# A change to a kernel

A Trainium2 kernel in Tile. Each change is traced through the code before it is run; then its result is given, and at the end why.

## The inputs

From the reference program:

~~~python
D_MODEL = 1024
BATCH = 1
SEQ = 1024
DEPTH = 1
CHUNK = 64
Q_BLOCK = 128
SB_HEADS = 16
SB_HEAD_DIM = D_MODEL // SB_HEADS
SB_WIDTH = SB_HEADS * SB_HEAD_DIM
CONV_WIDTH = D_MODEL
CONV_K = 3
N_BRANCH = 2
FFN_HIDDEN = -(-8 * D_MODEL // (3 * 256)) * 256
IN_WIDTH = 3 * SB_WIDTH + 3 * CONV_WIDTH + N_BRANCH * D_MODEL
EPS = 1e-6
kernel_name = "stickbreak_shortconv_griffin_adaln_block"
_drawn_inputs = setup_inputs
def setup_inputs(seed: int = 0) -> dict:
    key = jax.random.key(seed)
    ks = jax.random.split(key, 18)
    f32 = jnp.float32
    def nrm(k, shape, fan_in):
        return jax.random.normal(k, shape, f32) * (fan_in ** -0.5)
    def gain(k, shape):
        return 1.0 + 0.02 * jax.random.normal(k, shape, f32)
    return {
        "x": jax.random.normal(ks[0], (BATCH, SEQ, D_MODEL), f32),
        "c": jax.random.normal(ks[1], (BATCH, D_MODEL), f32),
        "ada_w": nrm(ks[2], (DEPTH, D_MODEL, 6 * D_MODEL), D_MODEL),
        "ada_b": 0.02 * jax.random.normal(ks[3], (DEPTH, 6 * D_MODEL), f32),
        "ln1_g": gain(ks[4], (DEPTH, D_MODEL)),
        "w_in": nrm(ks[5], (DEPTH, D_MODEL, IN_WIDTH), D_MODEL),
        "q_norm_g": gain(ks[6], (DEPTH, SB_HEAD_DIM)),
        "k_norm_g": gain(ks[7], (DEPTH, SB_HEAD_DIM)),
        "conv_w": nrm(ks[8], (DEPTH, CONV_K, CONV_WIDTH), CONV_K),
        "w_branch_a": nrm(ks[9], (DEPTH, SB_WIDTH, D_MODEL), SB_WIDTH),
        "w_branch_b": nrm(ks[10], (DEPTH, CONV_WIDTH, D_MODEL), CONV_WIDTH),
        "w_out": nrm(ks[11], (DEPTH, D_MODEL, D_MODEL), D_MODEL),
        "ln2_g": gain(ks[12], (DEPTH, D_MODEL)),
        "w_ffn_gate": nrm(ks[13], (DEPTH, D_MODEL, FFN_HIDDEN), D_MODEL),
        "w_ffn_up": nrm(ks[14], (DEPTH, D_MODEL, FFN_HIDDEN), D_MODEL),
        "w_ffn_down": nrm(ks[15], (DEPTH, FFN_HIDDEN, D_MODEL), FFN_HIDDEN),
    }
def setup_inputs(seed=0):
    import zlib
    import numpy as np
    out = dict(_drawn_inputs(seed))
    spreads = {}
    factors = {'ln1_g': 2.738, 'q_norm_g': 8.0, 'k_norm_g': 8.0, 'ln2_g': 5.273}
    for name, (base, spread) in spreads.items():
        noise = np.random.default_rng([zlib.crc32(name.encode()), seed]).standard_normal(out[name].shape)
        drawn = base * np.exp(spread * noise) if base else spread * noise
        out[name] = __import__('jax').numpy.asarray(drawn.astype(out[name].dtype))
    for name, factor in factors.items():
        out[name] = (out[name] * factor).astype(out[name].dtype)
    return out
~~~

## The kernel

This version passes the check below. Parts that the changes do not touch are left out, as marked.

~~~python
from contextlib import ExitStack
import numpy as np
import concourse.bass as bass
import concourse.tile as tile
from concourse import mybir
from concourse.masks import make_identity
F32 = mybir.dt.float32
F32R = mybir.dt.float32r
AF = mybir.ActivationFunctionType
ALU = mybir.AluOpType
AX = mybir.AxisListType
PSUM = bass.MemoryType.PSUM
DRAM = bass.MemoryType.DRAM
P = 128
T = 1024
D = 1024
KT = D // P
H = 16
DH = 64
HID = 2816
SECS = (2, 4, 3, 5)
NH = HID // P
EPS = 1e-6
def block_kernel(tc, x, x_t, cols, ada_1, ada_2, ada_row, w_q, w_kv, w_v1, w_cg, w_a, w_b, w_o, w_g, w_u, w_d, out):
    nc = tc.nc
    st = ExitStack()
    const = st.enter_context(tc.tile_pool(name="const", bufs=1, reuse_waits="tile"))
    bigp = st.enter_context(tc.tile_pool(name="bigp", bufs=1, reuse_waits="tile"))
    drp = st.enter_context(tc.tile_pool(name="drp", bufs=1, space=DRAM))
    uid = [0]
    def nm(s):
        uid[0] += 1
        return f"{s}_{uid[0]}"
    def big():
        return bigp.tile([P, KT, 512], F32R, tag="big", bufs=4, name=nm("big"))
    wps = [None, 0]
    def open_w(name, n):
        es = ExitStack()
        wps[:] = [es.enter_context(tc.tile_pool(name=name, bufs=1, reuse_waits="tile")), n]
        return es
    def load_w(src):
        wp, bufs = wps
        raw = gw.tile([P, 1024], F32, tag="raw", bufs=GR, name=nm("raw"))
        nc.sync.dma_start(raw, src)
        hi = wp.tile([P, 1024], F32R, tag="whi", bufs=bufs, name=nm("whi"))
        lo = wp.tile([P, 1024], F32R, tag="wlo", bufs=bufs, name=nm("wlo"))
        nc.scalar.activation(hi, raw, AF.Copy)
        nc.vector.tensor_tensor(out=lo, in0=raw, in1=hi.bitcast(F32), op=ALU.subtract)
        return hi, lo
    d_q = [drp.tile([KT, P, T], F32, name=f"d_q{e}") for e in range(2)]
    d_k = [drp.tile([KT, P, T], F32, name=f"d_k{e}") for e in range(2)]
    d_v = [drp.tile([T + 1, n], F32, name=f"d_v{n}_{e}") for e, n in enumerate((512, 256, 256))]
    d_yb = [[drp.tile([P, KT, 512], F32, name=f"d_yb{e}{n}") for n in range(2)] for e in range(2)]
    d_ya = [drp.tile([P, KT, 512], F32, name=f"d_ya{n}") for n in range(2)]
    d_sga = drp.tile([KT, P, T], F32, name="d_sga")
    d_sgb = drp.tile([KT, P, T], F32, name="d_sgb")
    d_y = drp.tile([KT, P, T], F32, name="d_y")
    d_mb = drp.tile([KT, P, T], F32, name="d_mb")
    d_x1 = drp.tile([KT, P, T], F32, name="d_x1")
    d_t = {q: drp.tile([P, 2, 4, 512], F32, name=f"d_t{q}") for q in (6, 3, 5, 4)}
# ... lines 61 to 70 stand in the diff
    sel0 = const.tile([P, 30], F32, name="sel0")
    nc.vector.memset(sel0, 0.0)
    nc.vector.memset(sel0[:DH, 14:15], 1.0)
    nc.vector.memset(sel0[DH:, 15:16], 1.0)
    sel = const.tile([P, 30], F32R, name="sel")
    nc.scalar.activation(sel, sel0, AF.Copy)
    nhalf = const.tile([P, 8], F32, name="nhalf")
    nc.vector.memset(nhalf, -0.5)
    cst = const.tile([P, 98], F32, name="cst")
    nc.scalar.dma_start(cst, cols)
    ct, ln1, ln2 = cst[:, 0:8], cst[:, 8:16], cst[:, 16:24]
    acol = cst[:, 24:56].rearrange("p (m k) -> p m k", m=4)
    cw = cst[:, 56:80].rearrange("p (k t) -> p k t", k=8)
    qgc, kgc = cst[:, 80:81], cst[:, 81:82]
    gcol = cst[:, 82:98].rearrange("p (m k) -> p m k", m=2)
    nc.vector.tensor_scalar(out=qgc, in0=qgc, scalar1=0.125, scalar2=None, op0=ALU.mult)
    mod = const.tile([P, 4, 8], F32, name="mod")
    gmod = const.tile([P, 2, 8], F32, name="gmod")
    onec = const.tile([P, 1], F32, name="onec")
    nc.vector.memset(onec, 1.0)
# ... lines 91 to 96 stand in the diff
            r = pool.tile([P, 8], F32, tag="rs_r", bufs=3, name=nm("rs_r"))[:, :w]
# ... lines 98 to 107 stand in the diff
    def tt(eng, out, a, b, op):
        eng.tensor_tensor(out=out, in0=a, in1=b, op=op)
    psA = ExitStack()
    pps = psA.enter_context(tc.tile_pool(name="psA", bufs=1, space=PSUM, reuse_waits="tile"))
    def ps_pj():
        return pps.tile([P, 512], F32, tag="pj", bufs=6, name=nm("pj"))
    def ps_tr():
        return pps.tile([P, 512], F32, tag="tr", bufs=2, name=nm("tr"))
    md = ps_pj()
    GR, NG, GS, GS2 = 2, 2, 4, 3
    gws = ExitStack()
    gw = gws.enter_context(tc.tile_pool(name="wpl", bufs=1, reuse_waits="tile"))
    sw = open_w("wpa", 6)
    def in_order(i0):
        prev = {}
        for i in nc.cur_bb.bb.instructions[i0:]:
            if i.engine in prev:
                tc.add_manual_dep(i, prev[i.engine].name,
                                  mybir.DependencyInfo(mybir.DependencyClass.NoSync, mybir.DependencyReason.DATA),
                                  reason="in_order")
            prev[i.engine] = i
        return [prev[e] for e in prev if e in (nc.vector.engine, nc.scalar.engine)]
    sx = ExitStack()
    xp = sx.enter_context(tc.tile_pool(name="phx", bufs=1, side="right", reuse_waits="tile"))
    sa_ = ExitStack()
    adp = sa_.enter_context(tc.tile_pool(name="adp", bufs=1, side="right", reuse_waits="tile"))
    i0 = len(nc.cur_bb.bb.instructions)
    s1 = ExitStack()
    sp = s1.enter_context(tc.tile_pool(name="start", bufs=1, reuse_waits="tile"))
    xts = xp.tile([P, KT, T], F32, name="xts")
    def xt(k, n=None):
        ns = slice(0, T) if n is None else slice(n * 512, n * 512 + 512)
        return xts[:, k, ns]
    xqs = [bigp.tile([P, 4, D], F32, tag="big", bufs=4, name=nm("xq")) for n in range(2)]
    xq = [xqs[i // 4][:, i % 4, :] for i in range(8)]
    rs = sp.tile([P, T], F32, name="rs")
    cab = sp.tile([P, D], F32, name="cab")
    nc.scalar.dma_start(cab, ada_row[0:1, :].broadcast_to([P, D]))
    for i in range(8):
        nc.sync.dma_start(xq[i], x[i * P:(i + 1) * P, :])
    def load_x(k):
        nc.sync.dma_start(xt(k), x_t[k])
    wq = []
    MC0, MC = 3, 2
    ads = []
    def load_ada(e):
        ad = adp.tile([P, 2, D], F32, tag="ada", bufs=2, name=nm("ada")) if e % 3 < 2 else sp.tile(
            [P, 2, D], F32, tag="ada", bufs=1, name=nm("ada"))
        nc.sync.dma_start(ad, ada_1[e])
        ads.append(ad)
    def load_wq(qt):
        wp, bufs = wps
        raw = gw.tile([P, 1024], F32, tag="raw", bufs=GR, name=nm("raw"))
        nc.sync.dma_start(raw, w_kv[qt // 4, qt % 4])
        hi = wp.tile([P, 1024], F32R, tag="whi", bufs=bufs, name=nm("whi"))
        lo = wp.tile([P, 1024], F32R, tag="wlo", bufs=bufs, name=nm("wlo"))
        wraw.append(raw)
        wq.append((hi, lo))
    wraw = []
    def split_hi(k):
        cs = slice(k % 2 * 512, k % 2 * 512 + 512)
        nc.scalar.activation(wq[k // 2][0][:, cs], wraw[k // 2][:, cs], AF.Copy)
# ... lines 170 to 173 left out
    def split_w(q):
        hi, lo = wq[q]
        nc.scalar.activation(hi, wraw[q], AF.Copy)
# ... lines 177 to 186 left out
    a1 = const.tile([P, 8], F32, name="a1")
    def mod_sum(e):
# ... lines 189 to 192 left out
        nc.vector.tensor_tensor(out=mod[:, 0:2, e], in0=msum, in1=acol[:, 0:2, e], op=ALU.add)
        nc.vector.scalar_tensor_tensor(out=a1[:, e:e + 1], in0=mod[:, 1, e:e + 1], scalar=1.0,
# ... lines 195 to 199 left out
    for i in range(8):
# ... lines 201 to 205 left out
        if i % 4 == 3:
            rts.append(rstd_of(ss1[:, i - 3:i + 1], 1.0 / D, sp, 4, eng=nc.vector))
# ... lines 208 to 215 left out
        src = xt(k, *n)
        nc.vector.scalar_tensor_tensor(out=src, in0=src, scalar=a1[:, k:k + 1],
                                       in1=rsp[n[0]] if n else rs, op0=ALU.mult, op1=ALU.mult)
    def make_hi(k, n):
        src = xt(k, n)
        nc.scalar.activation(hh[n][:, k, :], src, AF.Identity, bias=mod[:, 0, k:k + 1])
    def make_lo(k, n):
        src = xt(k, n)
        nc.vector.scalar_tensor_tensor(out=hl[n][:, k, :], in0=src, scalar=mod[:, 0, k:k + 1],
                                       in1=hh[n][:, k, :].bitcast(F32), op0=ALU.add, op1=ALU.subtract)
    def mm_tok(ps, i, w, k0, k1, parts=(0, 1, 2)):
        n, t0 = i // 4, (i % 4) * P
        for k in range(k0, k1):
# ... lines 229 to 247 left out
    for n in range(2):
        nc.scalar.activation(rs[:, n * 512:(n + 1) * 512], rsp[n], AF.Copy)
# ... lines 250 to 256 left out
    def real(k, i0, i1):
        for parts in ((0,), (1,), (2,)):
            for i in range(i0, i1):
# ... lines 260 to 278 left out
    s1.close()
    sa_.close()
    s2 = ExitStack()
    ap = s2.enter_context(tc.tile_pool(name="pha", bufs=1, reuse_waits="tile"))
    s2b = ExitStack()
    mp = s2b.enter_context(tc.tile_pool(name="phm", bufs=1, side="right", reuse_waits="tile"))
    dsh = const.tile([P, 4], F32, name="dsh")
    def factors():
        tt(nc.vector, dsh, mod[:, 0, 4:8], mod[:, 0, 0:4], ALU.subtract)
        for j in range(4):
# ... lines 289 to 291 left out
            def parts(q, t):
                ts = mp.tile([P, 2, 512], F32R, tag="ts", bufs=3, name=nm("ts"))
                nc.scalar.activation(ts[:, 0], t, AF.Copy)
# ... lines 295 to 300 left out
            fac_of(b[0][0], mod[:, 0, j:j + 1], b[1][1], ALU.add)
            yield
            fac_of(b[1][0], mod[:, 0, 4 + j:5 + j], b[0][0], ALU.subtract)
# ... lines 304 to 311 left out
    def finish_k(ps, i, ch):
        sq = gw.tile([P, 512], F32, tag="wlo", bufs=GS, name=nm("qsq"))
        nc.scalar.activation(sq, ps, AF.Square)
        ss = ap.tile([P, 8], F32, tag="qss", bufs=3, name=nm("qss"))
        nc.vector.tensor_reduce(out=ss, in_=sq.rearrange("p (h d) -> p h d", d=DH), op=ALU.add, axis=AX.X)
# ... lines 317 to 332 left out
    def finish_v(ps, i):
# ... lines 334 to 336 left out
        else:
            nc.scalar.activation(vs, ps, AF.Copy)
# ... lines 339 to 348 left out
    ends = in_order(i0)
    for e in range(3):
        nc.scalar.dma_start(d_v[e][0:1], mk[0:1, :d_v[e].shape[1]])
    def more():
        with tc.issue_after(ends[0]), tc.issue_after(ends[1]):
            next(ml, None)
    for cc in (1, 2):
        w = wq[4:] if cc == 1 else [load_w(w_kv[cc, j]) for j in range(4)]
        for i in range(8):
# ... lines 358 to 361 left out
            tails.append(finish_k(ps, i, cc - 1))
# ... lines 363 to 370 left out
    ftx = ExitStack()
    ftp = ftx.enter_context(tc.tile_pool(name="phft", bufs=1, side="right", reuse_waits="tile"))
# ... lines 373 to 377 left out
    def g_raw(src):
        raw = gw.tile([P, 1024], F32, tag="raw", bufs=GR, name=nm("raw"))
        last_raw[0] = nc.sync.dma_start(raw, src)
        return raw
    last_raw = [None]
    split_at = [gw]
    def g_split(src):
        split_at.append(split_at.pop(0))
        hi, lo = (split_at[0].tile([P, 512], F32R, tag=t_, bufs=GS if split_at[0] is gw else GS2, name=nm(t_))
                  for t_ in ("whi", "wlo"))
        nc.scalar.activation(hi, src, AF.Copy)
# ... lines 389 to 391 left out
    def g_prod(w, q):
        ps = g_bank()
        half_prod(ps, w, *fac[q])
# ... lines 395 to 399 left out
    pre = {}
    def first_two(g):
        sec, j = gates[g]
        raw = g_raw(w_of(sec, j))
        return g_prod(g_split(raw[:, :512]), 0), g_prod(g_split(raw[:, 512:]), 1)
    for g in range(NG):
        pre[g] = first_two(g)
# ... lines 407 to 412 left out
    s2.close()
    sw.close()
    sg_ = ExitStack()
    gp = sg_.enter_context(tc.tile_pool(name="phg1", bufs=1, reuse_waits="tile"))
    split_at.append(gp)
# ... lines 418 to 423 left out
    def mods_later():
        csb, cab = g_big()[:, :D], gp.tile([P, D], F32, tag="tr", bufs=2, name=nm("cab"))
        nad = 0
        nc.scalar.dma_start(cab, ada_row[0:1, :].broadcast_to([P, D]))
# ... lines 428 to 430 left out
        for q, sec in enumerate(SECS):
            ms = gp.tile([P, 8], F32, tag="msum", bufs=2, name=nm("msum"))
            for k in range(KT):
                tag = ("uu", "sq", "uu", "sq", "tr")[nad % 5]
                ad = g_big()[:, :D] if tag == "uu" else gp.tile([P, D], F32, tag=tag, bufs=2, name=nm("ad"))
# ... lines 436 to 440 left out
            if sec in (3, 4):
                tt(nc.vector, mod[:, sec - 1], ms, acol[:, sec - 1], ALU.add)
# ... lines 443 to 453 left out
    def put_q(c, m, n):
        sq2, hl_ = (gp.tile([P, 2, 512], F32R, tag=t_, bufs=2, name=nm("gt")) for t_ in ("sq", "tr"))
# ... lines 456 to 459 left out
        nc.scalar.activation(sh, c, AF.Copy)
# ... lines 461 to 463 left out
        pmm.append((m, n, sh, sl))
    def sum_q(m, n, *sq):
        for t in sq:
            nc.tensor.matmul(ssq[n], sel[:, 14 - 2 * m:30 - 2 * m], t, start=(nss[n] == 0), stop=(nss[n] == 15))
            nss[n] += 1
    def end_q():
        ss = [g_tile()[:H] for n in range(2)]
        for n in range(2):
            nc.scalar.activation(ss[n], ssq[n], AF.Copy)
# ... lines 473 to 484 left out
    def put_u(c, m, n):
# ... lines 486 to 494 left out
        elif not uc.get(m):
            raise ValueError(m)
        y = g_tile()
        nc.scalar.activation(y, u[:, s + 2:s + 514], AF.Copy, scale=cw[:, m, 2:3])
# ... lines 499 to 507 left out
    for g, (sec, j) in enumerate(gates):
        raw, raw2 = raws
        p1, p2 = pre[g] if g in pre else (g_prod(g_split(raw[:, :512]), 0), g_prod(g_split(raw[:, 512:]), 1))
        a11, a12, a21, a22 = raw[:, :512], raw[:, 512:], raw2[:, :512], raw2[:, 512:]
        s1, s2_, s3, s4 = (gp.tile([P, 512], F32, tag=f"ws{q}", bufs=1, name=nm("ws")) for q in range(4))
        tt(nc.gpsimd, s3, a11, a21, ALU.subtract)
        tt(nc.gpsimd, s2_, a22, s3, ALU.subtract)
        tt(nc.gpsimd, s1, a21, a22, ALU.add)
        ws4 = nc.gpsimd.tensor_tensor(out=s4, in0=a12, in1=s2_, op=ALU.subtract)
        if g + 1 < len(gates):
            raws = two_raw(g + 1)
        c11, c21, c12, c22 = (gp.tile([P, 512], F32, tag=f"c{q}", bufs=2, name=nm("c")) for q in range(4))
        def put(c, m, n):
            if sec == 5:
                pend.append((c, m, n))
            elif sec > 2:
                nc.scalar.activation(c, c, AF.Sigmoid)
                nc.scalar.dma_start((d_sga, d_sgb)[sec - 3][m, :, n * 512:(n + 1) * 512], c)
            elif sec == 1:
                ccs[m, n] = c
            elif n == 1 and m >= 4:
                ccs["late"] = c
            else:
                put_u(c, m, n)
                if n == 0 and m >= 4:
                    put_u(ccs["late"], m, 1)
        def later():
# ... lines 535 to 538 left out
            elif g > 3 and not pmm:
                with tc.issue_after(ws4.ins):
                    next(eq, None)
        nc.scalar.activation(c11, p1, AF.Copy)
        p4 = g_prod(g_split(a22), 3) if g + 1 == len(gates) else None
        p6 = g_prod(g_split(s2_), 5)
        tt(nc.vector, c21, p6, c11, ALU.add)
        tt(nc.vector, c11, p2, c11, ALU.add)
        put(c11, j, 0)
        later()
        p5 = g_prod(g_split(s1), 4)
        tt(nc.vector, c12, p5, c21, ALU.add)
        p7 = g_prod(g_split(s3), 6)
# ... lines 552 to 554 left out
        tt(nc.vector, c21, p7, c21, ALU.add)
        p3 = g_prod(g_split(s4), 2)
        tt(nc.vector, c12, p3, c12, ALU.add)
        put(c12, j, 1)
        later()
        p4 = p4 or g_prod(g_split(a22), 3)
        tt(nc.vector, c21, p4, c21, ALU.add)
        later()
        put(c21, j + 4, 0)
# ... lines 564 to 574 left out
    psB = ExitStack()
    pps = psB.enter_context(tc.tile_pool(name="psB", bufs=1, space=PSUM, reuse_waits="tile"))
    fpool = ExitStack()
    fp = fpool.enter_context(tc.tile_pool(name="phf", bufs=1, reuse_waits="tile"))
    fqpool = ExitStack()
    ptp = fqpool.enter_context(tc.tile_pool(name="php", bufs=1, side="right", reuse_waits="tile"))
    fq = fqpool.enter_context(tc.tile_pool(name="phg", bufs=1, side="right", reuse_waits="tile"))
    s3 = ExitStack()
    bp = s3.enter_context(tc.tile_pool(name="phb", bufs=1, reuse_waits="tile"))
    NPT = 5
    pts = [ptp.tile([P, D], F32, name=f"pt{j}") for j in range(NPT)]
    def att_load(h):
        pr, e0 = h // 2, (h % 2) * DH
        sqt = bp.tile([P, T], F32R, tag="sq", bufs=2, name=nm("sqt"))
# ... lines 589 to 602 left out
    def att_dv(h):
# ... lines 604 to 608 left out
        nc.scalar.activation(vt[:, :, :DH], dv, AF.Copy)
# ... lines 610 to 615 left out
    def turn_vlast(e, vl):
# ... lines 617 to 619 left out
        nc.scalar.activation(vlast[:, 8 * e:8 * e + 8].rearrange("p h i -> p (h i)"), tr[:DH, :64], AF.Copy)
# ... lines 621 to 628 left out
    def att_scores(h, i):
        sqt, skh, skl = hd[h]
        n = (i + 1) * P
        off = D - n
# ... lines 633 to 643 left out
        rev = slice(D - 1, off - 1 if off else None, -1)
        nc.vector.tensor_tensor_scan(out=pt[:, rev], data0=pt[:, rev], data1=mk[:, rev], initial=1.0,
                                     op0=ALU.mult, op1=ALU.max)
        yield m / 512 * 0.43
    def att_trans(h, i):
        pt, off = ptof.pop((h, i)), D - (i + 1) * P
        for b0 in range(0, i + 1, 4):
# ... lines 651 to 661 left out
            nc.scalar.activation(th[:, :nb, c0:c0 + P], src, AF.Copy)
# ... lines 663 to 686 left out
    def attention():
        steps = [(h, i) for h in range(H) for i in (LAST if h == H - 1 else ORDER)]
        for s in range(len(steps) + DAV):
            if s < len(steps):
                h, i = steps[s]
                if s % 8 == (0 if h else 3) and h + 1 < H:
                    with tc.issue_after(lastld[0].ins):
# ... lines 694 to 696 left out
                if s == 54:
                    with tc.issue_after(lastld[0].ins):
# ... lines 699 to 710 left out
    def load_ch(src):
        raw = g_raw(src)
        return g_split(raw[:, :512]), g_split(raw[:, 512:])
    def mm_ch(ps, w, ah, al, k0=0, k1=KT):
        for k in range(k0, k1):
# ... lines 716 to 720 left out
    def fillers():
        for e in range(2):
            w = []
            for j in range(2):
                with tc.issue_after(lastld[0].ins) if e else ExitStack():
                    raw = g_raw(w_v1[e, j])
                w += [g_split(raw[:, :512]), g_split(raw[:, 512:])]
            for i in range(8):
# ... lines 729 to 739 left out
                nc.scalar.activation(vs, ps, AF.Copy)
# ... lines 741 to 743 left out
        for m, n in [(m, n) for m in range(KT - 2) for n in range(2)] + [(m, n) for n in range(2) for m in (KT - 2, KT - 1)]:
# ... lines 745 to 757 left out
            nc.scalar.activation(yh, y, AF.Copy)
# ... lines 759 to 763 left out
        for n in range(2):
            yh.append(big())
            yl.append(big())
# ... lines 767 to 786 left out
    fl = fillers()
    ta = tf = 0.0
    ratio = (FILL - TAIL) / ATT
    def fill(to):
        nonlocal tf
        while tf < to:
            d_ = next(fl, None)
            if d_ is None:
                break
            tf += d_
    with tc.high_priority():
# ... lines 798 to 801 left out
        for j in range(HEAD):
            next(fl)
    at_ = attention()
    while True:
        with tc.high_priority():
            ca_ = next(at_, None)
        if ca_ is None:
            break
        ta += ca_
        with tc.issue_after(lastz[0].ins):
            fill(min(ta * ratio, FILL - TAIL))
    fill(FILL - TAIL)
    with tc.issue_after(lastav[0].ins):
        for _ in fl:
# ... lines 816 to 818 left out
    scp = ExitStack()
    cpa = scp.enter_context(tc.tile_pool(name="phca", bufs=1, side="right", reuse_waits="tile"))
    wo = []
    def split_wo(raw, pool, bufs, tags=("whi", "wlo", "whi", "wlo")):
        for c in range(2):
            hi = pool.tile([P, 512], F32R, tag=tags[2 * c], bufs=bufs, name=nm("whi"))
            lo = pool.tile([P, 512], F32R, tag=tags[2 * c + 1], bufs=bufs, name=nm("wlo"))
            src = raw[:, c * 512:(c + 1) * 512]
            nc.scalar.activation(hi, src, AF.Copy)
            tt(nc.vector, lo, src, hi.bitcast(F32), ALU.subtract)
            wo.append((hi, lo))
    slots = [("va", 1), ("vb", 1), ("skl", 2), ("sq", 2), ("skh", 2), ("vt", 2), ("skl", 2), ("sq", 2), ("skh", 2),
             ("ath", 3), ("atl", 3), ("ath", 3), ("atl", 3), ("ath", 3), ("atl", 3), ("vt", 2)]
    yah, yal = ([[None] * KT for n in range(2)] for e in range(2))
    for n in range(2):
        for k in range(KT):
            yr = fp.tile([P, 512], F32, tag="yr", bufs=2, name=nm("yr"))
            nc.sync.dma_start(yr, d_ya[n][:, k, :])
            tag, bufs = slots[n * KT + k]
            ya2 = bp.tile([P, 2, 512], F32R, tag=tag, bufs=bufs, name=nm("ya"))
            h_, l_ = ya2[:, 0], ya2[:, 1]
            nc.scalar.activation(h_, yr, AF.Copy)
            tt(nc.vector, l_, yr, h_.bitcast(F32), ALU.subtract)
            yah[n][k], yal[n][k] = h_, l_
    mh, mlo = [None] * 2, [None] * 2
    for m in range(KT):
        if m == KT - 1:
            split_wo(g_raw(w_o[0]), cpa, 1, ("c00", "c10", "c01", "c11"))
        w = load_ch(w_a[m])
        for n in range(2):
            sa = fp.tile([P, 512], F32, tag="sgi", bufs=2, name=nm("sgi"))
            nc.sync.dma_start(sa, d_sga[m, :, n * 512:(n + 1) * 512])
            mb = fp.tile([P, 512], F32, tag="st", bufs=3, name=nm("mb"))
            nc.sync.dma_start(mb, d_mb[m, :, n * 512:(n + 1) * 512])
            ps = ps_f()
            mm_ch(ps, w, yah[n], yal[n])
            nc.vector.tensor_tensor(out=sa, in0=ps, in1=sa, op=ALU.mult)
            nc.vector.tensor_tensor(out=sa, in0=sa, in1=mb, op=ALU.add)
            if m == 0:
                mh[n] = big()
                mlo[n] = big()
            nc.scalar.activation(mh[n][:, m, :], sa, AF.Copy)
            nc.vector.tensor_tensor(out=mlo[n][:, m, :], in0=sa, in1=mh[n][:, m, :].bitcast(F32), op=ALU.subtract)
    s3.close()
    fpool.close()
    gws.close()
    psB.close()
    psD = ExitStack()
    pps = psD.enter_context(tc.tile_pool(name="psD", bufs=1, space=PSUM, reuse_waits="tile"))
    sw = ExitStack()
    wp = sw.enter_context(tc.tile_pool(name="wpd", bufs=1, reuse_waits="tile"))
    s6 = ExitStack()
    dp = s6.enter_context(tc.tile_pool(name="phd", bufs=1, reuse_waits="tile"))
    s5 = ExitStack()
    hp = s5.enter_context(tc.tile_pool(name="phh", bufs=1, side="right", reuse_waits="tile"))
# ... lines 874 to 880 stand in the diff
        hi = wp.tile([P, 512], F32R, tag="whi", bufs=9, name=nm("whi"))
        lo = wp.tile([P, 512], F32R, tag="wlo", bufs=9, name=nm("wlo"))
        nc.scalar.activation(hi, src, AF.Copy)
        nc.vector.tensor_tensor(out=lo, in0=src, in1=hi.bitcast(F32), op=ALU.subtract)
        return hi, lo
    pend_split = []
    def split_next():
        hi, lo, src = pend_split.pop(0)
        nc.scalar.activation(hi, src, AF.Copy)
        tt(nc.vector, lo, src, hi.bitcast(F32), ALU.subtract)
    def plan_split(src, pool=None, bufs=9):
        pool = pool or wp
        hi = pool.tile([P, 512], F32R, tag="whi", bufs=bufs, name=nm("whi"))
        lo = pool.tile([P, 512], F32R, tag="wlo", bufs=bufs, name=nm("wlo"))
        pend_split.append((hi, lo, src))
        return hi, lo
    a2 = const.tile([P, 8], F32, name="a2")
    nc.vector.scalar_tensor_tensor(out=a2, in0=mod[:, 3, :], scalar=1.0, in1=ln2, op0=ALU.add, op1=ALU.mult)
    dsh2 = const.tile([P, 4], F32, name="dsh2")
    tt(nc.vector, dsh2, mod[:, 2, 4:8], mod[:, 2, 0:4], ALU.subtract)
    xb = [[hp.tile([P, 4, 512], F32, name=f"xb{e}{n}") for n in range(2)] for e in range(2)]
    acc = [None, None]
    def load_xi(m, n):
        xi = dp.tile([P, 512], F32, tag="xr", bufs=2, name=nm("xr"))
        nc.sync.dma_start(xi, x_t[m, :, n * 512:n * 512 + 512])
        return xi
    def wo_prod(m, n):
        ps = bank()
        mm_ch(ps, wo[2 * m:2 * m + 2], mh[n], mlo[n])
        return ps
    def wo_end(m, n, ps, xi):
        x1 = xb[m // 4][n][:, m % 4, :]
        nc.vector.scalar_tensor_tensor(out=x1, in0=ps, scalar=gmod[:, 0, m:m + 1], in1=xi, op0=ALU.mult, op1=ALU.add)
        if m == 0:
            acc[n] = dp.tile([P, 512], F32, tag="acc", bufs=2, name=nm("acc"))
            sq = acc[n]
        else:
            sq = dp.tile([P, 512], F32, tag="sq", bufs=2, name=nm("sq"))
        nc.scalar.activation(sq, x1, AF.Square)
        nc.scalar.dma_start(d_x1[m, :, n * 512:n * 512 + 512], x1)
        if 0 < m < KT - n:
            tt(nc.gpsimd, acc[n], acc[n], sq, ALU.add)
        return sq
    def sum2(n, parts):
        ss = bank()
        for i in range(4):
            for q, s in enumerate(parts):
                nc.tensor.matmul(ss[:, i:i + 1], s[:, i * P:(i + 1) * P], onec, start=(q == 0), stop=(q == len(parts) - 1))
        return rstd_of(ss[:, :4], 1.0 / D, dp, 4, eng=nc.vector)
    def spread2(r):
        rb = bank()
        for i in range(4):
            nc.tensor.matmul(rb[:, i * P:(i + 1) * P], r[:, i:i + 1].broadcast_to([P, P]), ident, start=True, stop=True)
        return rb
    def norm2(m, n, rb):
        x1 = xb[m // 4][n][:, m % 4, :]
        nc.vector.scalar_tensor_tensor(out=x1, in0=x1, scalar=a2[:, m:m + 1], in1=rb, op0=ALU.mult, op1=ALU.mult)
        return x1
    def split_b(hi, lo, m, x1):
        nc.scalar.activation(hi, x1, AF.Identity, bias=mod[:, 2, m:m + 1])
        nc.vector.scalar_tensor_tensor(out=lo, in0=x1, scalar=mod[:, 2, m:m + 1], in1=hi.bitcast(F32), op0=ALU.add,
                                       op1=ALU.subtract)
    NJ = NH // 2
    def prod(ps, w, q):
        half_prod(ps, w, rh[q], rl[q])
    i0 = len(nc.cur_bb.bb.instructions)
    stt = nc.vector.scalar_tensor_tensor
    xs = lambda e, n, j: xb[e][n][:, j]
    def wo_weights(m):
        raw = load_raw(w_o[m])
        for c in range(2):
            k = 2 * m - 2 + c
            wo.append(plan_split(raw[:, c * 512:(c + 1) * 512], *(() if k < 9 else (dp, 5))))
    xis = {(0, 0): load_xi(0, 0)}
    wo_weights(1)
    wo_weights(2)
    split_next()
    split_next()
    for m in range(KT):
        nxt = (m + 1, 0) if m + 1 < KT else (0, 1)
        xis[nxt] = load_xi(*nxt)
        if m + 3 < KT:
            wo_weights(m + 3)
        for _ in range(2 if m + 2 < KT else 0):
            split_next()
        ps = wo_prod(m, 0)
        wo_end(m, 0, ps, xis.pop((m, 0)))
    bh, bl = big(), big()
    rh = [bh[:, 0:4], bh[:, 4:8], None, None, None, None, None]
    rl = [bl[:, 0:4], bl[:, 4:8], None, None, None, None, None]
    PRE = [(0, 0), (0, 1), (1, 0), (1, 1)]
    pw = []
    def pre_weights(g):
# ... lines 974 to 991 stand in the diff
                nc.scalar.activation(xs(1, 0, k - 4), xs(1, 0, k - 4), AF.Identity, bias=mod[:, 2, k:k + 1])
# ... lines 993 to 1011 stand in the diff
    def ctile(tag, pool=None):
        return (pool or cp).tile([P, 512], F32, tag=tag, bufs=1, name=nm(tag))
    pre = {}
    def pre_prod(g, half):
        ps = bank()
# ... lines 1017 to 1030 stand in the diff
    th, tl = big(), big()
    rh[4], rh[5], rl[4], rl[5] = th[:, 4:8], th[:, 0:4], tl[:, 4:8], tl[:, 0:4]
# ... lines 1033 to 1107 stand in the diff
    wq4 = plan_split(a22)
# ... lines 1109 to 1115 stand in the diff
    def ct(tag, bufs):
        return cp.tile([P, 512], F32, tag=tag, bufs=bufs, name=nm(tag))
    def strassen(j, e, src):
        c12, c22 = ct(f"c2{e}", 1), ct(f"c3{e}", 1)
        if (j, e) == (0, 0):
            c11, c21 = ca[0]
            tt(nc.vector, c12, p5, c21, ALU.add)
            tt(nc.vector, c22, p7, c12, ALU.add)
            tt(nc.vector, c21, p7, c21, ALU.add)
# ... lines 1125 to 1135 stand in the diff
                p1, p2 = bank(), bank()
                prod(p1, split(a11), 0)
                prod(p2, split(a12), 1)
# ... lines 1139 to 1153 stand in the diff
        tt(nc.vector, c12, q5, c21, ALU.add)
        q7 = bank()
        prod(q7, split(s3), 6)
        tt(nc.vector, c22, q7, c12, ALU.add)
        tt(nc.vector, c21, q7, c21, ALU.add)
        q3 = bank()
        prod(q3, split(s4), 2)
        tt(nc.vector, c12, q3, c12, ALU.add)
        q4 = bank()
        prod(q4, split(a22), 3)
        tt(nc.vector, c21, q4, c21, ALU.add)
        return c11, c12, c21, c22
    d_f = {(q, j): drp.tile([P, 1024], F32, name=f"d_f{q}_{j}") for q in range(7) for j in range(NJ)}
    def put_f(q, j, src):
        fs = cp.tile([P, 2, 512], F32R, tag="fs", bufs=3, name=nm("fs"))
        nc.scalar.activation(fs[:, 0], src, AF.Copy)
# ... lines 1170 to 1179 stand in the diff
        feng = nc.vector if j == NJ - 1 else nc.gpsimd
        put_f(0, j, f11)
        put_f(1, j, f21)
        fa, fb = ct("fa", 1), ct("fb", 1)
        tt(feng, fa, f12, f22, ALU.add)
        tt(feng, fb, fa, f11, ALU.subtract)
        put_f(5, j, fb)
        put_f(4, j, fa)
        tt(feng, fb, f21, fb, ALU.subtract)
        tt(feng, fa, f11, f12, ALU.subtract)
        put_f(6, j, fa)
        put_f(2, j, fb)
        put_f(3, j, f22)
    s7.close()
    scp.close()
    s6.close()
    s8 = ExitStack()
    e2 = s8.enter_context(tc.tile_pool(name="phe2", bufs=1, reuse_waits="tile"))
    wd = [bigp.tile([P, 4, 1024], F32, tag="big", bufs=4, name=nm("wd")) for n in range(4)]
    wd = [w_[:, n, :] for w_ in wd for n in range(4)] + [e2.tile([P, 1024], F32, name=nm("wdx")) for n in range(2 * NJ - 16)]
    def get_f(q, j):
        f = e2.tile([P, 2, 512], F32R, tag="f", bufs=6, name=nm("f"))
        last_f[0] = nc.sync.dma_start(f.rearrange("p a t -> p (a t)").bitcast(F32), d_f[q, j])
        return f
    last_f = [None]
    ftiles = {}
    def load_wd(ht, ch):
        cs = slice(ch * 512, ch * 512 + 512)
        nc.sync.dma_start(wd[ht][:, cs], w_d[ht * P:(ht + 1) * P, cs])
    for ht in range(NJ):
        load_wd(ht, 0)
        if ht < 7:
            ftiles[0, ht] = get_f(0, ht)
    u2t = [e2.tile([P, 512], F32, name=f"u2t{t}") for t in range(4)]
    vt = [e2.tile([P, 512], F32, name=f"vt{t}") for t in range(4)]
    def down(ps, q, rhs, last=False):
        def mm(t, j, f, w):
            c = slice(0, 512) if len(ps) == 4 or t < 3 else slice(t // 4 * 256, t // 4 * 256 + 256)
            o = ps[t][:, :c.stop - c.start]
            wh, wl = (v[:, t % 4 * P:(t % 4 + 1) * P] for v in w)
            nc.tensor.matmul(o, wh, f[:, 0, c], start=(j == 0), stop=False)
            nc.tensor.matmul(o, wh, f[:, 1, c], start=False, stop=False)
            nc.tensor.matmul(o, wl, f[:, 0, c], start=False, stop=(j == NJ - 1))
        ts = range(4) if len(ps) == 4 else (0, 1, 2, 3, 7)
        held = []
        for j in range(NJ):
            f = ftiles.pop((q, j)) if (q, j) in ftiles else get_f(q, j)
            if q in (1, 2, 5):
                with tc.issue_after(last_f[0].ins):
                    load_wd(j if q == 5 else NJ + j, 0 if q == 1 else 1)
            w = split(rhs(j))
            if last and j >= NJ - 4:
                held.append((j, f, w))
# ... lines 1233 to 1238 left out
    def finish(src, add, n, t, ch):
# ... lines 1240 to 1242 left out
        with tc.issue_after(last_f[0].ins):
# ... lines 1244 to 1248 left out
    R0, R1 = wd[:NJ], wd[NJ:]
    c0, c1 = slice(0, 512), slice(512, 1024)
    pa = [bank() for t in range(4)]
    down(pa, 0, lambda j: R0[j][:, c0])
    for t in range(4):
        nc.scalar.activation(u2t[t], pa[t], AF.Copy)
    pb = [bank() for t in range(4)]
# ... lines 1256 to 1272 left out
    p3 = [e2.tile([P, 512], F32, name=f"p3{t}") for t in range(4)]
    pa = [bank() for t in range(4)]
    down(pa, 2, lambda j: R1[j][:, c1])
    for t in range(4):
        nc.scalar.activation(p3[t], pa[t], AF.Copy)
    pb = [bank() for t in range(4)]
# ... lines 1279 to 1281 left out
    pa = [bank() for t in range(4)]
    down(pa, 4, r_t1)
    for t in range(4):
        tt(nc.vector, vt[t], pa[t], u2t[t], ALU.add)
        finish(p3[t], vt[t], 0, t, 1)
    pb = [bank() for t in range(4)]
# ... lines 1288 to 1291 left out
    pa = [bank() for t in range(4)]
    pa = {t: b for t, b in zip((0, 1, 2, 3, 7), pa + [bank()])}
    for t in range(4):
        xo = e2.tile([P, 512], F32, tag="xo", bufs=2, name=nm("xo"))
        with tc.issue_after(last_f[0].ins):
# ... lines 1297 to 1300 left out
        for e, c, ps in ((nc.sync, slice(0, 256), pa[3]), (nc.scalar, slice(256, 512), pa[7])) if t == 3 else (
                (nc.sync, slice(0, 512), pa[t]),):
# ... lines 1303 to 1309 left out
def kernel(x, c, ada_w, ada_b, ln1_g, w_in, q_norm_g, k_norm_g, conv_w,
# ... lines 1311 to 1321 left out
    ab = np.asarray(ada_b)[0].reshape(6, D)
# ... lines 1323 to 1329 left out
    arrays = {
# ... lines 1331 to 1333 left out
        "ada_1": cc(aw[:, :, :2].transpose(3, 4, 2, 0, 1).reshape(KT, P, 2, D)),
        "ada_2": cc(aw[:, :, SECS].transpose(2, 3, 4, 0, 1).reshape(4, KT, P, D)),
        "ada_row": cc(np.asarray(c)),
        "w_q": tcols(wi[:, :D]),
        "w_kv": rows(np.concatenate([wi[:, 2 * D:2 * D + 512], wi[:, D:2 * D]], axis=1)),
        "w_v1": cc(wi[:, 2 * D + 512:3 * D].reshape(2, 4, P, 2, 256).transpose(3, 0, 2, 1, 4).reshape(2, 2, P, 1024)),
        "w_cg": tcols(wi[:, 3 * D:]).reshape(5, KT, P, 1024),
# ... lines 1341 to 1343 left out
        "w_g": tcols(np.asarray(w_ffn_gate)[0]),
        "w_u": tcols(np.asarray(w_ffn_up)[0]),
# ... lines 1346 to 1351 left out
    aps["out"] = nc.dram_tensor("out", (D, T), F32, kind="ExternalOutput").ap()
# ... lines 1353 to 1355 left out
    return r.results[0]["out"].T.reshape(1, T, D)
~~~

## The check

Each version is built for the chip and then run in the instruction-level simulator with its race detector on. The run must end, and the outputs must be finite and agree with the reference within bounds. A version can fail by a data race, a semaphore race, a deadlock, NaN or inf, wrong values, a read of memory that it has not written, or a refusal by the build. The simulator fills memory that was never written with NaN and refuses most reads of bytes that still belong to an earlier tile. Tile gives a tile its slot at its first write; tiles of one tag take their slots in the order in which the code first writes them, while other ready work may be reordered; a deadlock over slots is found when the kernel is built.

## Change 1, to the kernel above

~~~diff
--- before.py
+++ after.py
@@ -61,10 +61,6 @@
     d_h = [drp.tile([P, 4, 512], F32, name=f"d_h{e}") for e in range(2)]
     ident = const.tile([P, P], F32, name="dm")
     make_identity(nc, ident)
-    mk = const.tile([P, D], F32, name="mk")
-    nc.gpsimd.memset(mk, 0.0)
-    nc.gpsimd.affine_select(out=mk[:, D - P:], in_=mk[:, D - P:], compare_op=ALU.is_ge, fill=1.0, base=-1,
-                            pattern=[[-1, P]], channel_multiplier=1)
     one = const.tile([P, 1], F32, name="one")
     nc.vector.memset(one, 1.0)
     nc.scalar.activation(one, one, AF.Sigmoid)
@@ -91,6 +87,10 @@
     rqs = ExitStack()
     rqp = rqs.enter_context(tc.tile_pool(name="rqp", bufs=1, side="right", reuse_waits="tile"))
     rq = rqp.tile([P, 2, 8, H], F32, name="rq")
+    mk = rqp.tile([P, D], F32, name="mk")
+    nc.gpsimd.memset(mk, 0.0)
+    nc.gpsimd.affine_select(out=mk[:, D - P:], in_=mk[:, D - P:], compare_op=ALU.is_ge, fill=1.0, base=-1,
+                            pattern=[[-1, P]], channel_multiplier=1)
     def rstd_of(ss, scale, pool, w, r=None, eng=nc.gpsimd):
         m = pool.tile([P, 8], F32, tag="rs_m", bufs=3, name=nm("rs_m"))
         if r is None:
@@ -98,10 +98,10 @@
         eng.tensor_scalar(out=m[:, :w], in0=ss, scalar1=scale, scalar2=EPS, op0=ALU.mult, op1=ALU.add)
         nc.gpsimd.tensor_tensor(out=r, in0=m[:, :w], in1=nhalf[:, :w], op=ALU.pow)
         return r
-    def half_prod(ps, w, fh, fl):
+    def half_prod(ps, w, fh, fl, k0=0, k1=4):
         wh = w[0].rearrange("p (k m) -> p k m", k=4)
         wl = w[1].rearrange("p (k m) -> p k m", k=4)
-        for k in range(4):
+        for k in range(k0, k1):
             nc.tensor.matmul(ps, wh[:, k, :], fh[:, k, :], start=(k == 0), stop=False)
             nc.tensor.matmul(ps, wh[:, k, :], fl[:, k, :], start=False, stop=False)
             nc.tensor.matmul(ps, wl[:, k, :], fh[:, k, :], start=False, stop=(k == 3))
@@ -874,7 +874,7 @@
     def bank():
         return pps.tile([P, 512], F32, tag="e", bufs=8, name=nm("e"))
     def load_raw(src):
-        raw = wp.tile([P, 1024], F32, tag="raw", bufs=3, name=nm("raw"))
+        raw = wp.tile([P, 1024], F32, tag="raw", bufs=4, name=nm("raw"))
         nc.sync.dma_start(raw, src)
         return raw
     def split(src):
@@ -974,18 +974,25 @@
         j, e = PRE[g]
         raw = load_raw((w_g, w_u)[e][j])
         pw.append((plan_split(raw[:, :512]), plan_split(raw[:, 512:])))
+    spre = []
+    def sums_in_place(ra, rc, s2=None):
+        a11, a12, a21, a22 = ra[:, :512], ra[:, 512:], rc[:, :512], rc[:, 512:]
+        tt(nc.gpsimd, a11, a11, a21, ALU.subtract)
+        if s2 is not None:
+            tt(nc.gpsimd, s2, a22, a11, ALU.subtract)
+            tt(nc.gpsimd, a12, a12, s2, ALU.subtract)
+        tt(nc.gpsimd, a21, a21, a22, ALU.add)
+        return a21, s2, a11, a12, a22
     todo = {2: (0,), 3: (1, 2), 4: (3,), 5: (4, 5), 6: (6,), 7: (7,)}
+    rsum = []
     for m in range(KT):
         if m + 1 < KT:
             xis[m + 1, 1] = load_xi(m + 1, 1)
-        if m < 3:
+        if m < 4:
             pre_weights(m)
-        elif m == 3:
-            pre_weights(3)
-        elif m == 4:
-            ra = load_raw(w_g[0])
-        elif m == 5:
-            rc = load_raw(w_g[NJ])
+        elif m < 6:
+            src = (w_g, w_u)[m - 4]
+            rsum.append((load_raw(src[0]), load_raw(src[NJ])))
         for k in todo.get(m, ()):
             split_b(bh[:, k], bl[:, k], k, norm2(k, 0, rb))
             if k >= 4:
@@ -993,19 +1000,15 @@
         if 2 <= m < 6:
             split_next()
             split_next()
-        if m == 6:
-            a11, a12, a21, a22 = ra[:, :512], ra[:, 512:], rc[:, :512], rc[:, 512:]
-            s1, s2, s3, s4 = a21, wp.tile([P, 512], F32, name="s2"), a11, a12
-            tt(nc.gpsimd, s3, a11, a21, ALU.subtract)
-            tt(nc.gpsimd, s2, a22, s3, ALU.subtract)
+        if m >= 6:
+            spre.append(sums_in_place(*rsum[m - 6], *((wp.tile([P, 512], F32, name="s2"),) if m == 6 else ())))
         ps = wo_prod(m, 1)
         if m == 0:
             r = sum2(0, (acc[0],))
         elif m == 1:
             rb = spread2(r)
         sq = wo_end(m, 1, ps, xis.pop((m, 1)))
-    tt(nc.gpsimd, s4, a12, s2, ALU.subtract)
-    tt(nc.gpsimd, s1, a21, a22, ALU.add)
+    tt(nc.vector, acc[1], acc[1], sq, ALU.add)
     def split_f(q, j, x1, eng=None):
         nc.scalar.activation(rh[q][:, j], x1, AF.Copy)
         tt(eng or nc.vector, rl[q][:, j], x1, rh[q][:, j].bitcast(F32), ALU.subtract)
@@ -1017,14 +1020,17 @@
         prod(ps, pw[g][half], half)
         return ps
     ca = [(ctile(f"c0{e}", cpa), ctile(f"c1{e}", cpa)) for e in range(2)]
-    wq4 = plan_split(s4)
+    s1, s2, s3, s4, a22 = spre[0]
+    wq3 = plan_split(s4)
+    p1 = pre_prod(0, 0)
+    r = sum2(1, (acc[1],))
     split_next()
-    p1 = pre_prod(0, 0)
-    r = sum2(1, (acc[1], sq))
-    p2 = pre_prod(0, 1)
     nc.scalar.activation(ca[0][1], p1, AF.Copy)
-    tt(nc.vector, ca[0][0], p2, ca[0][1], ALU.add)
+    p2 = bank()
+    half_prod(p2, pw[0][1], rh[1], rl[1], 0, 2)
     rb1 = spread2(r)
+    half_prod(p2, pw[0][1], rh[1], rl[1], 2, 4)
+    p1 = pre_prod(1, 0)
     s6.close()
     s6 = ExitStack()
     ep = s6.enter_context(tc.tile_pool(name="phe", bufs=1, reuse_waits="tile"))
@@ -1033,75 +1039,74 @@
     for q in (6, 2, 3):
         rh[q] = ep.tile([P, 4, 512], F32R, name=f"rh{q}")
         rl[q] = ep.tile([P, 4, 512], F32R, name=f"rl{q}")
-    p1 = pre_prod(1, 0)
     def n_b22(j):
         norm2(4 + j, 1, rb1)
         nc.scalar.activation(rh[2][:, j], xs(1, 1, j), AF.Identity, bias=mod[:, 2, 4 + j:5 + j])
     def n_b12(j):
         norm2(j, 1, rb1)
+        tt(nc.gpsimd, xs(0, 0, j), xs(0, 1, j), xs(0, 0, j), ALU.subtract)
     def l_b22(j):
         stt(out=rl[2][:, j], in0=xs(1, 1, j), scalar=mod[:, 2, 4 + j:5 + j], in1=rh[2][:, j].bitcast(F32), op0=ALU.add,
             op1=ALU.subtract)
     def f_t3(j):
-        stt(out=xs(1, 1, j), in0=xs(1, 1, j), scalar=dsh2[:, j:j + 1], in1=xs(0, 1, j), op0=ALU.add, op1=ALU.subtract)
-        tt(nc.gpsimd, xs(0, 1, j), xs(0, 1, j), xs(0, 0, j), ALU.subtract)
+        stt(out=xs(0, 1, j), in0=xs(1, 1, j), scalar=dsh2[:, j:j + 1], in1=xs(0, 1, j), op0=ALU.add, op1=ALU.subtract)
+        nc.scalar.activation(rh[6][:, j], xs(0, 1, j), AF.Copy)
     def f_t2(j):
-        stt(out=xs(0, 0, j), in0=xs(0, 0, j), scalar=mod[:, 2, j:j + 1], in1=xs(1, 1, j), op0=ALU.add, op1=ALU.add)
-        nc.scalar.activation(rh[5][:, j], xs(0, 0, j), AF.Copy)
+        stt(out=xs(1, 1, j), in0=xs(1, 1, j), scalar=mod[:, 2, 4 + j:5 + j], in1=xs(0, 0, j), op0=ALU.add,
+            op1=ALU.subtract)
+        nc.scalar.activation(rh[5][:, j], xs(1, 1, j), AF.Copy)
     def f_lo(q, j, src, eng=nc.vector):
         tt(eng, rl[q][:, j], src, rh[q][:, j].bitcast(F32), ALU.subtract)
+    n_b12(0)
     n_b22(0)
-    n_b12(0)
+    tt(nc.vector, ca[0][0], p2, ca[0][1], ALU.add)
+    nc.scalar.activation(ca[1][1], p1, AF.Copy)
+    n_b12(1)
     n_b22(1)
     l_b22(0)
     f_t3(0)
+    f_t2(0)
+    p2 = pre_prod(1, 1)
+    pre[1, 0] = pre_prod(2, 0), pre_prod(2, 1)
+    pre[1, 1] = pre_prod(3, 0), pre_prod(3, 1)
+    p3 = bank()
+    prod(p3, wq3, 2)
+    n_b12(2)
+    n_b22(2)
+    tt(nc.vector, ca[1][0], p2, ca[1][1], ALU.add)
+    l_b22(1)
+    f_t3(1)
+    f_t2(1)
+    f_lo(5, 0, xs(1, 1, 0))
+    n_b12(3)
+    n_b22(3)
+    l_b22(2)
+    f_t3(2)
+    f_t2(2)
+    f_lo(5, 1, xs(1, 1, 1))
     wq6 = plan_split(s2)
     split_next()
-    p2 = pre_prod(1, 1)
-    nc.scalar.activation(ca[1][1], p1, AF.Copy)
-    tt(nc.vector, ca[1][0], p2, ca[1][1], ALU.add)
-    pre[0, 1] = ca[1]
-    n_b12(1)
-    f_t2(0)
-    l_b22(1)
-    f_t3(1)
-    n_b22(2)
-    f_lo(5, 0, xs(0, 0, 0))
-    pre[1, 0] = pre_prod(2, 0), pre_prod(2, 1)
-    n_b12(2)
-    f_t2(1)
-    l_b22(2)
-    f_t3(2)
-    n_b22(3)
-    f_lo(5, 1, xs(0, 0, 1))
-    n_b12(3)
-    pre[1, 1] = pre_prod(3, 0), pre_prod(3, 1)
-    f_t2(2)
     l_b22(3)
     f_t3(3)
-    f_lo(5, 2, xs(0, 0, 2))
     f_t2(3)
-    p3 = bank()
-    prod(p3, wq4, 2)
-    for j in range(4):
-        nc.scalar.activation(rh[4][:, j], xs(0, 1, j), AF.Copy)
-        if j == 0:
-            f_lo(5, 3, xs(0, 0, 3))
-        f_lo(4, j, xs(0, 1, j))
-        tt(nc.gpsimd, xs(1, 0, j), xs(1, 0, j), xs(0, 0, j), ALU.subtract)
+    f_lo(5, 2, xs(1, 1, 2))
+    f_lo(5, 3, xs(1, 1, 3))
     c11, c21 = ca[0]
     p6 = bank()
     prod(p6, wq6, 5)
     wq5 = plan_split(s1)
     split_next()
     for j in range(4):
-        split_f(6, j, xs(1, 1, j))
-    tt(nc.vector, c21, p6, c21, ALU.add)
+        nc.scalar.activation(rh[4][:, j], xs(0, 0, j), AF.Copy)
+        f_lo(4, j, xs(0, 0, j))
+        f_lo(6, j, xs(0, 1, j), nc.gpsimd)
     p5 = bank()
     prod(p5, wq5, 4)
     wq7 = plan_split(s3)
     split_next()
+    tt(nc.vector, c21, p6, c21, ALU.add)
     for j in range(4):
+        tt(nc.gpsimd, xs(1, 0, j), xs(1, 0, j), xs(1, 1, j), ALU.subtract)
         split_f(3, j, xs(1, 0, j))
     p7 = bank()
     prod(p7, wq7, 6)
@@ -1109,7 +1114,14 @@
     split_next()
     p4 = bank()
     prod(p4, wq4, 3)
-    in_order(i0)
+    s1, s2, s3, s4, a22 = spre[1]
+    s2 = xs(0, 0, 0)
+    tt(nc.gpsimd, s2, a22, s3, ALU.subtract)
+    tt(nc.gpsimd, s4, s4, s2, ALU.subtract)
+    uq6 = plan_split(s2)
+    split_next()
+    ends = in_order(i0)
+    pre[0, 1] = ca[1]
     s5.close()
     s7 = ExitStack()
     cp = s7.enter_context(tc.tile_pool(name="phc2", bufs=1, side="right", reuse_waits="tile"))
@@ -1125,11 +1137,13 @@
             tt(nc.vector, c12, p3, c12, ALU.add)
             tt(nc.vector, c21, p4, c21, ALU.add)
             return c11, c12, c21, c22
-        raw = load_raw(src[j])
-        a11, a12 = raw[:, :512], raw[:, 512:]
         if (j, e) == (0, 1):
             c11, c21 = pre[j, e]
+            s1, s2, s3, s4, a22 = spre[1]
+            w6 = uq6
         else:
+            raw = load_raw(src[j])
+            a11, a12 = raw[:, :512], raw[:, 512:]
             if (j, e) in pre:
                 p1, p2 = pre[j, e]
             else:
@@ -1139,15 +1153,16 @@
             c11, c21 = (ctile(f"c{q}{e}", cpa) for q in range(2))
             nc.scalar.activation(c21, p1, AF.Copy)
             tt(nc.vector, c11, p2, c21, ALU.add)
-        raw2 = load_raw(src[j + NJ])
-        a21, a22 = raw2[:, :512], raw2[:, 512:]
-        s1, s2, s3, s4 = (ct(f"ws{q}", 1) for q in range(4))
-        tt(nc.gpsimd, s3, a11, a21, ALU.subtract)
-        tt(nc.gpsimd, s2, a22, s3, ALU.subtract)
-        tt(nc.gpsimd, s1, a21, a22, ALU.add)
-        tt(nc.gpsimd, s4, a12, s2, ALU.subtract)
+            raw2 = load_raw(src[j + NJ])
+            a21, a22 = raw2[:, :512], raw2[:, 512:]
+            s1, s2, s3, s4 = (ct(f"ws{q}", 1) for q in range(4))
+            tt(nc.gpsimd, s3, a11, a21, ALU.subtract)
+            tt(nc.gpsimd, s2, a22, s3, ALU.subtract)
+            tt(nc.gpsimd, s1, a21, a22, ALU.add)
+            tt(nc.gpsimd, s4, a12, s2, ALU.subtract)
+            w6 = split(s2)
         q6 = bank()
-        prod(q6, split(s2), 5)
+        prod(q6, w6, 5)
         tt(nc.vector, c21, q6, c21, ALU.add)
         q5 = bank()
         prod(q5, split(s1), 4)
@@ -1170,10 +1185,13 @@
         tt(nc.vector, fs[:, 1], src, fs[:, 0].bitcast(F32), ALU.subtract)
         (nc.gpsimd if j == NJ - 1 else nc.scalar).dma_start(d_f[q, j], fs.rearrange("p a t -> p (a t)").bitcast(F32))
     for j in range(NJ):
-        gate = strassen(j, 0, w_g)
-        for o in gate:
-            nc.scalar.activation(o, o, AF.Silu)
-        up = strassen(j, 1, w_u)
+        with ExitStack() as late:
+            for i in ends if j == 0 else ():
+                late.enter_context(tc.issue_after(i))
+            gate = strassen(j, 0, w_g)
+            for o in gate:
+                nc.scalar.activation(o, o, AF.Silu)
+            up = strassen(j, 1, w_u)
         f11, f12, f21, f22 = gate
         for o, u in zip(gate, up):
             tt(nc.vector, o, u, o, ALU.mult)
~~~

### Trace

1. The hunks, in order.
 - `mk` ([P, D] F32, 4 KiB per partition) leaves `const` for `rqp`, on the right side, with its memset and `affine_select`.
 - `half_prod` gains `k0, k1`, with defaults 0 and 4.
 - `load_raw`: tag `raw` in `wp` goes from 3 to 4 slots.
 - Second output loop: `sums_in_place`, `rsum` and `spre`. Four raws are loaded at m=4 and m=5, with GpSimd sums at m=6 and m=7. The last square is added into `acc[1]` on Vector.
 - After the loop: `wq3` is split, `sum2(1, (acc[1],))` takes one part, and `p2` is done in two halves around `spread2(r)`.
 - Factor section: the contents of `xs(0,0)`, `xs(0,1)` and `xs(1,1)` are reassigned, factors 2, 3, 4, 5 and 6 are re-ordered, and `p3` moves up.
 - End of the section: the S2 of `w_u` goes into `xs(0,0,0)`, with `uq6`, `ends`, and `pre[0,1]` set late.
 - `strassen`: (0,1) uses `spre[1]` and `uq6`; other pairs load as before. In the j loop, for j=0 only, the two `strassen` calls and the Silu are put under `issue_after`.

2. `mk`: who writes it, and how long does it live? Memset and select come directly after the tile call. The printed readers are the DMAs into `d_v[e][0:1]` and the scan's `data1=mk[:, rev]`. The line closing `rqs` is left out, so lifetime cannot be settled here. For space, 4 KiB leaves `const` and one raw slot (1024 × 4 = 4096 bytes) enters `wp`, so the FFN phase nets zero if `rqs` is closed by then.

3. Split queue: does each `split_next()` pop the intended entry? The wo plans number 14: 4 before the first loop and 10 in m=0..4. Pops are 2, then 2 each for m=0..5, also 14. The `pw` plans number 8, popped two each at m=2..5. Then `wq3`, `wq6`, `wq5`, `wq7`, `wq4` and `uq6` each have one plan and one pop. The queue is empty at each new plan.

4. `whi`/`wlo`, 9 slots. wo entries k=0..8 take all nine. At m=2 the two `pw` splits want the slots of k=0,1 (wo of m=1), read last by `wo_prod(1, 1)`, which is earlier. At m=5 they want k=6,7, wo of m=4, also earlier. `wq3` wants k=8, read by `wo_prod(5, 1)`. No cycle.

5. `raw`, 4 slots. The four `pw` raws hold them. At m=4 the `w_g` loads take the slots of pw0 and pw1, split at m=2 and m=3. At m=5 `w_u[0]` takes pw2's, split at m=4, and `w_u[NJ]` takes pw3's, whose split follows in the same trip. That split needs `wo_prod(4, 1)` and no later load, so the sync queue waits and then moves on. The next loads come at j=1, after the readers of `spre`.

6. In-place sums: a11 becomes a11−a21 = S3, s2 = a22−S3, a12 becomes a12−S2 = S4, and a21 becomes a21+a22 = S1. The return order S1, S2, S3, S4, a22 matches `s1, s2, s3, s4, a22 = spre[0]`. For m=7 only S3 and S1 are made. Later `tt(nc.gpsimd, s2, a22, s3, ...)` and `tt(nc.gpsimd, s4, s4, s2, ...)` finish it. All operands are SBUF, which GpSimd may access.

7. `acc[1]`: the GpSimd adds cover m=1..6, since `0 < m < KT - n` with n=1. The seventh square is the returned `sq`, added by `tt(nc.vector, acc[1], acc[1], sq, ALU.add)` before `sum2`. The total is complete.

8. `p2` in halves: k=0,1, then `spread2(r)` into another bank, then k=2,3. `start` is only at k=0 and `stop` at k=3. The Trainium skill (PSUM page) says that `first_mm` clears only the bank that it writes, so the group survives.

9. Factor algebra for one j. `n_b12`: xs00 becomes B12−B11 = T1, the shift cancelling. `f_t3`: xs01 becomes xs11 + (s1−s0) − xs01 = B22−B12 = T3. `f_t2`: xs11 becomes xs11 + s1 − T1 = B22−T1 = T2. Last, xs10 − xs11 = B21−T2. Factors 4, 6, 5 and 3 agree with the old ones. `l_b22(j)` precedes `f_t2(j)` for every j, so B22 is not lost first.

10. Is factor 2 complete when `p3` reads it? The tiles `rh[2]` and `rl[2]` are fresh `ep` tiles from the `for q in (6, 2, 3)` loop, with no contents. The writers are `nc.scalar.activation(rh[2][:, j], xs(1, 1, j), ...)` in `n_b22(j)` and `stt(out=rl[2][:, j], ...)` in `l_b22(j)`. The new order of calls is:
 - `n_b12(0)`, `n_b22(0)`, `n_b12(1)`, `n_b22(1)`, `l_b22(0)`, `f_t3(0)`, `f_t2(0)`;
 - `p2 = pre_prod(1, 1)`, the four products for `pre[1, 0]` and `pre[1, 1]`;
 - `p3 = bank()`, `prod(p3, wq3, 2)`;
 - only then `n_b22(2)`, `l_b22(1)`, `n_b22(3)`, `l_b22(2)`, `l_b22(3)`.

11. Run `prod(p3, wq3, 2)` by hand: it is `half_prod(ps, w, rh[2], rl[2])` with k=0..3.
 - k=0: `rh[2][:, 0]` and `rl[2][:, 0]` are written.
 - k=1: `rh[2][:, 1]` is written; `rl[2][:, 1]` is not, because `l_b22(1)` comes later in the code.
 - k=2 and k=3: neither `rh[2]` nor `rl[2]` is written.
 Could the calls be deferred? `prod` is an ordinary function whose matmuls are recorded at the call. Could dependency tracking push them later? It follows the order of accesses in the code, so a read recorded before a write makes the write wait for the read. `in_order(i0)` also chains each engine in that same order. The matmuls cannot move behind the missing writers.

12. What do those bytes hold? Each tile takes its slot at its first write, so the read addresses exist: `n_b22(0)` for `rh[2]`, `l_b22(0)` for `rl[2]`. Slices 1..3 of `rl[2]` and 2..3 of `rh[2]` have no write by these tiles. `ep` opens directly after `s6.close()` freed `dp`, so they are either bytes of earlier tiles or never written. The removed version issued its `p3` after `l_b22(3)`; the diff took it above those calls. The fault is a read before write on every schedule.

13. Banks, briefly: around `p3` the live ones are rb1, p2 of (1,1), four of `pre`, and p3, seven of eight. Later p4 takes p6's bank, which is free after `tt(nc.vector, c21, p6, c21, ...)`. No cycle.

14. The end: `s2 = xs(0, 0, 0)` is overwritten after its factor-4 reads, and `uq6` is split before `s5.close()`. In `strassen(0, 1)` S1, S3, S4 and a22 come from the raws, and S2 comes through `w6 = uq6`. This closes.

15. Ranking: the `mk` lifetime rests on an unseen line. Step 11 is certain on the printed lines: `prod(p3, wq3, 2)` consumes slices that are produced only afterwards. The forecast is a refused read of unwritten or foreign bytes at the k=1 matmul on `rl[2][:, 1]`, or at `rh[2][:, 2]`. If the read were let through, NaN or wrong values in `p3` would follow.

Verdict before the run: it reads memory that it has not written, or goes out of bounds (chance of passing: 3 in 100).

### Result

The version read memory that it had not written, or went out of bounds.

~~~text
RuntimeError: Attempt to read data for sbuf tensor rl2_11571 (id: 1617) accessed memory that's potentially conflicting with
  - wlo_2217_11011 (line 894, 
~~~

## Trying a fix

Step 11 found this fault: `rl2_11571` is the `rl[2]` that `prod(p3, wq3, 2)` reads. Line 894 is the `lo` tile in `plan_split`; the message is cut after it. `p3` must follow `l_b22(3)`, still ahead of `p6`.

~~~diff
--- before.py
+++ after.py
@@ -1070,6 +1070,4 @@
     pre[1, 0] = pre_prod(2, 0), pre_prod(2, 1)
     pre[1, 1] = pre_prod(3, 0), pre_prod(3, 1)
-    p3 = bank()
-    prod(p3, wq3, 2)
     n_b12(2)
     n_b22(2)
@@ -1088,4 +1086,6 @@
     split_next()
     l_b22(3)
+    p3 = bank()
+    prod(p3, wq3, 2)
     f_t3(3)
     f_t2(3)
~~~

At the new place all four slices of `rh[2]` and `rl[2]` are written in program order. No other bank is taken between the old and new places, so the bank sequence is unchanged, and `wq3` stays in its slot until `p3` has read it, while the next weight split, `wq6`, takes another slot of the nine. Its writers wait for no result of `p3`, so no cycle appears. The remaining risk is a second fault further on, in the left-out lines or the late sums; it looks small. Chance of passing: 88 in 100.

The patched version passed the check.

The pass bears out that `p3` came too early. The patch cures the fault and gives up the early place of `p3`, ahead of `n_b22(2)`; the rest of the change stays. The patched version was not run on a chip. "must follow `l_b22(3)`, still ahead of `p6`" claims too much: only the first half is required, and that of the undivided `prod`. By the code (not run), after `p6` is another place, since `p3` is first consumed in `strassen(0, 0)`.

## Why change 1 failed

The rule comes from the stated check: most reads of bytes that still belong to an earlier tile are refused, and this one was. Recorded program order does not supply a missing writer; it holds the later write behind the read. Before the change, `prod(p3, wq4, 2)` stood after `l_b22(3)`, so both parts of factor 2 were complete. By the code, a chip would be harmed too: the early `p3` would sum stale bytes into `c12` of the first gate tile (not run).

The trace in hindsight. The forecast was right. Steps 10 and 11 decided it by listing the calls before `prod(p3, wq3, 2)` and running k by hand. One slip: step 7 says "The seventh square is the returned `sq`". The squares run over m=0 to 7, with m=0 held in `acc[1]` itself, so the one added on Vector is the eighth. Its conclusion that the total is complete stands. Step 12 left open "either bytes of earlier tiles or never written"; the message settles on an earlier tile. Step 2 left the lifetime of `mk` on the unseen close of `rqs`. The patched version keeps that move and passed, so the check does not object to it; the same holds for the in-place sums and for the wait of p4 on p6's bank in step 13. The seven live banks that step 13 counts around the early `p3` are not tested by it, since it issues `p3` later.

To carry over. When a product is moved earlier among the calls that fill its factor slice by slice, list for every k it reads the call that writes the high part and the call that writes the low part, and require each to stand before the matmuls that read that k; for a product issued in one call, that means before the call.
